# A change to a kernel

A Trainium2 kernel in Tile for eight cores. Each change is traced through the code before it is run; then its result is given, and at the end why.

## The inputs

From the reference program:

~~~python
D_MODEL = 1024
BATCH = 1
SEQ = 2048
DEPTH = 1
CHUNK = 64
MIX_WIDTH = D_MODEL
POOL_WIDTH = MIX_WIDTH // 2
POOL_WINDOWS = (2, 4, 8, 16)
POOL_GROUPS = len(POOL_WINDOWS)
POOL_GROUP_DIM = POOL_WIDTH // POOL_GROUPS
DN_WIDTH = MIX_WIDTH - POOL_WIDTH
DN_HEADS = 4
DN_HEAD_DIM = DN_WIDTH // DN_HEADS
CONV_K = 4
IN_COLS = POOL_WIDTH + 4 * DN_WIDTH + 2 * DN_HEADS
MEM_LEN = 256
XA_HEADS = 4
XA_HEAD_DIM = D_MODEL // XA_HEADS
D_FF = 4 * D_MODEL
EPS = 1e-6
kernel_name = "hymba_pool_gdn_memxattn_layer"
_drawn_inputs = setup_float32
def setup_float32(seed: int = 0) -> dict:
    key = jax.random.key(0)
    ks = jax.random.split(key, 24)
    def nrm(k, shape, scale):
        return jax.random.normal(k, shape, jnp.float32) * scale
    def gain(k, shape):
        return 1.0 + 0.05 * jax.random.normal(k, shape, jnp.float32)
    L = DEPTH
    return {
        "x": nrm(ks[0], (BATCH, SEQ, D_MODEL), 1.0),
        "mem": nrm(ks[1], (BATCH, MEM_LEN, D_MODEL), 1.0),
        "norm_mix_g": gain(ks[2], (L, D_MODEL)),
        "w_in": nrm(ks[3], (L, D_MODEL, IN_COLS), D_MODEL ** -0.5),
        "w_pool": nrm(ks[4], (L, POOL_GROUPS, POOL_GROUP_DIM, POOL_GROUP_DIM), POOL_GROUP_DIM ** -0.5),
        "pool_scale": gain(ks[5], (L, POOL_WIDTH)),
        "conv_w": nrm(ks[6], (L, CONV_K, 3 * DN_WIDTH), CONV_K ** -0.5),
        "a_log": jnp.log(jax.random.uniform(ks[7], (L, DN_HEADS), jnp.float32, 1.0, 16.0)),
        "dt_bias": 0.5 + 0.1 * jax.random.normal(ks[8], (L, DN_HEADS), jnp.float32),
        "dn_out_norm_g": gain(ks[9], (L, DN_HEAD_DIM)),
        "w_out": nrm(ks[10], (L, MIX_WIDTH, D_MODEL), MIX_WIDTH ** -0.5),
        "norm_xattn_g": gain(ks[11], (L, D_MODEL)),
        "mem_norm_g": gain(ks[12], (L, D_MODEL)),
        "w_xq": nrm(ks[13], (L, D_MODEL, D_MODEL), D_MODEL ** -0.5),
        "w_xk": nrm(ks[14], (L, D_MODEL, D_MODEL), D_MODEL ** -0.5),
        "w_xv": nrm(ks[15], (L, D_MODEL, D_MODEL), D_MODEL ** -0.5),
        "w_xo": nrm(ks[16], (L, D_MODEL, D_MODEL), D_MODEL ** -0.5),
        "norm_mlp_g": gain(ks[17], (L, D_MODEL)),
        "w_up": nrm(ks[18], (L, D_MODEL, D_FF), D_MODEL ** -0.5),
        "w_down": nrm(ks[19], (L, D_FF, D_MODEL), D_FF ** -0.5),
        "final_norm_g": gain(ks[20], (D_MODEL,)),
    }
def setup_float32(seed=0):
    import zlib
    import numpy as np
    out = dict(_drawn_inputs(seed))
    spreads = {}
    factors = {'dt_bias': 8.0,
     'dn_out_norm_g': 3.243,
     'norm_xattn_g': 8.0,
     'mem_norm_g': 8.0,
     'norm_mlp_g': 6.526}
    for name, (base, spread) in spreads.items():
        noise = np.random.default_rng([zlib.crc32(name.encode()), seed]).standard_normal(out[name].shape)
        drawn = base * np.exp(spread * noise) if base else spread * noise
        out[name] = __import__('jax').numpy.asarray(drawn.astype(out[name].dtype))
    for name, factor in factors.items():
        out[name] = (out[name] * factor).astype(out[name].dtype)
    return out
def setup_inputs():
    return {k: jnp.asarray(v).astype(jnp.bfloat16) for k, v in setup_float32(0).items()}
~~~

## The kernel

This version passes the check below. Parts that the changes do not touch are left out, as marked.

~~~python
import math
from collections import deque
from contextlib import ExitStack
import concourse.bass as bass
from concourse import mybir
from concourse.libnrt import PhysicalAddress, get_dma_mask_from_physical, logical_to_physical_core_id
AF = mybir.ActivationFunctionType
ALU = mybir.AluOpType
AX = mybir.AxisListType
BF = mybir.dt.bfloat16
F32 = mybir.dt.float32
HF = mybir.dt.float16
P = 128
NCORES = 8
ROWS = 256
HALO = 16
D = 1024
EPS = 1e-6
EXPLN, SILU = 6, 18
LEVELS = (2, 4, 8, 16, 32, 64)
GROUPS = [list(range(NCORES))]
# ... lines 22 to 33 left out
def mid(ap, n):
    a = ap.unsqueeze(1)
    return a.to_broadcast([a.shape[0], n, a.shape[2]])
# ... lines 37 to 39 left out
class Kernel:
    def __init__(self, tc, ins, outs, es):
        self.tc, self.nc, self.ins, self.out = tc, tc.nc, ins, outs[0]
        self.cp = es.enter_context(tc.sbuf_pool(name="const", bufs=1))
        self.wp = es.enter_context(tc.sbuf_pool(name="wts", bufs=6))
        self.keep = es.enter_context(tc.sbuf_pool(name="keep", bufs=1))
        self.np = es.enter_context(tc.sbuf_pool(name="norm", bufs=2))
        self.pp = es.enter_context(tc.psum_pool(name="ps", bufs=6))
        self.rr = 0
    def ps(self, shape, dtype=F32, tag="mm", bufs=None):
        return self.pp.tile(shape, dtype, tag=tag, name=tag, bufs=bufs or (6 if tag == "mm" else 2))
    def copy(self, out, in_, eng=None):
        if eng is None:
            self.rr ^= 1
            eng = "v" if self.rr else "s"
        if eng == "v":
            self.nc.vector.tensor_copy(out, in_)
        else:
            self.nc.scalar.copy(out, in_)
    def rstd_from(self, out, ss, scale, eps_tile, bias=0.0):
# ... lines 60 to 63 left out
    def load_w(self, name, col0, ncols, k0=0, nk=8, pool=None, after=None):
        nc = self.nc
        w = (pool or self.wp).tile([P, nk, ncols], BF, tag="w", name="w")
        src = self.ins[name][0][k0 * P:(k0 + nk) * P, col0:col0 + ncols]
        ld = nc.sync.dma_start(w[:], src.rearrange("(k p) n -> p k n", p=P))
        if after is not None:
            self.tc.add_manual_dep(self.raw_inst(ld), after.name, mybir.DependencyInfo(
                mybir.DependencyClass.Sync, mybir.DependencyReason.DATA), reason="exchange first")
        return w
    def build(self):
# ... lines 74 to 85 left out
        with tc.sbuf_pool(name="late", bufs=1, reuse_waits="tile") as self.ap, \
                tc.sbuf_pool(name="lsmall", bufs=2, reuse_waits="tile") as self.sp, \
                tc.sbuf_pool(name="lwts", bufs=3, reuse_waits="tile") as self.lw:
            with tc.manual_schedule(engines=ORDERED):
                self.tail()
    def act_set(self, i):
        nc = self.nc
        ld = nc.scalar.add_instruction(mybir.InstLoadActFuncSet(
            name=nc.get_next_instruction_name(), act_func_set_id=i, ins=[], outs=[]))
        ld = self.raw_inst(ld)
        for f in self.act_group:
            self.after(ld, f)
        self.act_load, self.act_group = ld, []
# ... lines 99 to 103 left out
    def act(self, out, in_, func, **kw):
        r = self.raw_inst(self.nc.scalar.activation(out, in_, func, **kw))
        self.after(r, self.act_load)
        self.act_group.append(r)
# ... lines 108 to 113 left out
    def bcast_load(self, name, n, pool=None, eng=None):
        t = (pool or self.cp).tile([P, n], BF, name="bc_" + name)
        src = self.ins[name]
        src = src[0:1, :] if len(src.shape) == 2 else src[:].unsqueeze(0)
        (eng or self.nc.gpsimd).dma_start(t[:], src.to_broadcast([P, n]))
        return t
    def load_inputs(self):
        nc, ins = self.nc, self.ins
        x = ins["x"]
        self.xt = self.ap.tile([P, 2, D], BF, name="xt")
# ... lines 124 to 130 left out
        for i in range(2):
            nc.sync.dma_start(self.xt[:, i, :], x[0, bass.ds(self.pid_s * ROWS + i * P, P), :])
        nc.sync.dma_start(self.w_ba[:], ins["w_in"][0][:, 2560:2568].rearrange("(k p) n -> p k n", p=P))
        self.dtb = self.bcast_load("dt_bias", 4, eng=nc.sync)
        self.alog = self.bcast_load("a_log", 4, eng=nc.sync)
        self.w_k = self.load_w("w_in", 1024, 512)
        self.gains = self.cp.tile([13, P], BF, name="gains")
# ... lines 138 to 147 stand in the diff
        self.w_xv = self.cp.tile([P, 8, P], BF, name="w_xv")
        nc.sync.dma_start(self.w_xk[:], ins["w_xk"][0].rearrange("(k p) n -> p k n", p=P))
        nc.sync.dma_start(self.w_xv[:], ins["w_xv"][0].rearrange("(k p) n -> p k n", p=P))
        self.w_pool = self.cp.tile([P, 4, P], BF, name="w_pool")
        nc.sync.dma_start(self.w_pool[:], ins["w_pool"][0].rearrange("g c d -> c g d"))
    def consts(self):
        nc, cp = self.nc, self.cp
        pool, vec = nc.gpsimd, nc.vector
        f = lambda name, shape, dt: cp.tile(shape, dt, name=name)
        self.eps = f("eps", [P, 1], F32)
        self.nb = f("nb", [P, 1], F32)
        self.nhalf = f("nhalf", [P, 1], F32)
        self.onesb = f("onesb", [P, P], BF)
# ... lines 161 to 176 left out
        def select(name, dt, op, pattern, base, mult, src=None):
# ... lines 178 to 182 left out
        self.pw = cp.tile([P, HALO], F32, name="pw")
# ... lines 184 to 199 left out
        pt = self.ps([P, 56], HF, tag="tp")
# ... lines 201 to 206 left out
        self.m_inc = cp.tile([P, P], HF, name="m_inc")
# ... lines 208 to 219 left out
    def make_diag(self, t, eng=None):
        for j in range(4):
            c = j * 12 + t
            (eng or self.nc.gpsimd).tensor_scalar(self.taps(t, j), self.ident[:], self.cwT[:, c:c + 1], None, ALU.mult)
    def late_consts(self):
        nc, cp = self.nc, self.cp
        self.cnt = cp.tile([P, 4, HALO], F32, name="cnt")
        for g, w in enumerate((2, 4, 8, 16)):
            t = cp.tile([P, HALO], F32, name="cn%d" % g)
            nc.gpsimd.tensor_scalar(t[:], self.rc[:], 1.0 / w, -1.0 / w, ALU.max, ALU.add)
            nc.gpsimd.tensor_scalar(self.cnt[:, g, :], t[:], self.oh[:, 0:1], 1.0 / w, ALU.mult, ALU.add)
    def late_gains(self):
        nc, cp = self.nc, self.cp
        gh = cp.tile([13, P], HF, name="gh")
        nc.vector.tensor_copy(gh[:], self.gains[:])
        pt = self.ps([P, 13], HF, tag="tp")
        nc.tensor.transpose(pt[:], gh[:], self.ident[:13, :13])
# ... lines 237 to 245 stand in the diff
        ss = self.np.tile([P, 1], F32, name="ss", tag="ss", bufs=6)
        junk = self.np.tile([P, D], BF, name="junk", tag="junk" + eng, bufs=1)
        if eng == "s":
            nc.scalar.activation(junk[:n, :cols], src, AF.Square, accum_out=ss[:n])
        else:
            nc.vector.tensor_tensor_reduce(out=junk[:n, :cols], in0=src, in1=src, scale=1.0, scalar=0.0,
                                           op0=ALU.mult, op1=ALU.add, accum_out=ss[:n])
        return ss
    def transposes(self, src, n=P, cut=4):
        pts = [self.ps([P, hi - lo, n], HF, tag="tp") for lo, hi in ((0, cut), (cut, 8))]
        for k in range(8):
            out = pts[0][:, k, :] if k < cut else pts[1][:, k - cut, :]
            self.nc.tensor.transpose(out, src[:n, k * P:(k + 1) * P], self.ident[:n, :n])
        return pts
    def norm_in(self):
        nc, npool = self.nc, self.np
        self.hT = hT = self.ap.tile([P, 8, HALO + ROWS], HF, name="hT")
# ... lines 263 to 270 stand in the diff
        ss0 = self.sumsq(x0)
        self.rstd_from(rs[0][:], ss0[:], 1.0 / D, self.eps)
        self.rstd_from(rs[2][:HALO], ssh[:HALO], 1.0 / D, self.eps)
        ss1 = self.sumsq(x1)
        self.rstd_from(rs[1][:], ss1[:], 1.0 / D, self.eps)
        hn = [npool.tile([P, D], HF, name="hn", tag="hn") for _ in range(2)]
        hnh = self.ap.tile([HALO, D], HF, name="hnh", tag="c_q")
        rh = small()
        nc.vector.tensor_scalar(hn[0][:], x0, rs[0][:], None, ALU.mult)
        nc.vector.tensor_tensor(rh[:HALO], rs[2][:HALO], self.notfirst[:HALO], ALU.mult)
# ... lines 281 to 294 stand in the diff
            nc.scalar.activation(out[:, k, :], pts[0][:, k, :], AF.Copy, scale=gT[:, k:k + 1])
        nc.vector.tensor_tensor(out[:, 3:8, :], pts[1][:], bc(gT[:, 3:8], [P, 5, P]), ALU.mult)
    def proj_ba(self):
# ... lines 298 to 306 left out
        for _ in range(n):
# ... lines 308 to 313 left out
    def flush(self):
        while self.units or self.pend:
            self.fill()
    def unit(self, pe, ev=None):
        self.units.append((pe, ev))
    def proj_mm(self, w, h):
        pr = self.ps([P, HALO + ROWS])
# ... lines 321 to 331 left out
    def raw_tile(self):
        return self.sp.tile([P, 2, HALO + ROWS], HF, name="raw", tag="raw", bufs=4)
    def proj_units(self, name):
        w, t0 = {"q": (self.w_q, 0), "v": (self.w_v, 8)}[name]
        dst = self.ap.tile([P, 4, ROWS], HF, name="c_" + name)
        self.cs[name] = dst
        raws, st = {}, {}
# ... lines 339 to 353 left out
    def z_units(self):
        nc, hT = self.nc, self.hT
        self.zs = self.ap.tile([P, 2, 512], HF, name="zs")
        st = {}
        def z(i):
            def pe():
                st[i] = self.ps([P, 512])
# ... lines 361 to 366 stand in the diff
        return [z(0), z(1)]
    def k_path(self):
        nc, sp = self.nc, self.sp
        for t_ in (6, 7):
            self.make_diag(t_)
        self.X = {(li, c): sp.tile([P, 4, P], HF, name="X", tag="X%d%d" % (li, c), bufs=1)
                  for li in range(6) for c in range(2)}
        for x in self.X.values():
# ... lines 375 to 381 stand in the diff
        kh = self.ap.tile([P, 4, ROWS], HF, name="h_k")
        raws = [self.raw_tile() for _ in range(2)]
        g = self.ap.tile([P, 2, 4], F32, name="g")
        self.beta = beta = self.ap.tile([P, 2, 4], F32, name="beta")
        t = lambda n, s=(P, 2, 4), d=F32: sp.tile(list(s), d, name=n, bufs=1)
        t1, t2, t3, ea = t("t1"), t("t2"), t("t3"), t("ea", (P, 4))
        def ev_raw(h, pr):
            self.copy(raws[h // 2][:, h % 2, :], pr[:], "sv"[h // 2])
        def silu_k(hp, pc):
            sl = slice(hp * 2, hp * 2 + 2)
            e = sp.tile([P, 2, ROWS], F32, name="esig", tag="esig", bufs=1)
            self.act(e[:], pc[:], AF.Exp, scale=-1.0)
            self.act(e[:], e[:], AF.Ln, bias=1.0)
            self.act(e[:], e[:], AF.Exp, scale=-1.0)
            def mul():
                nc.vector.tensor_tensor(ck[:, sl, :], pc[:], e[:], ALU.mult)
                sq = sp.tile([P, 2, ROWS], BF, name="sq", tag="sq", bufs=1)
                nc.vector.tensor_tensor(sq[:], ck[:, sl, :], ck[:, sl, :], ALU.mult)
                return sq
            return mul
        def norm_k(hp, sq):
            sl = slice(hp * 2, hp * 2 + 2)
            pq = self.ps([P, 2, ROWS])
            nc.tensor.matmul(pq[:], lhsT=self.onesb[:], rhs=sq[:], start=True, stop=True)
            ln = sp.tile([P, 2, ROWS], F32, name="lnq", tag="lnq", bufs=1)
            self.act(ln[:], pq[:], AF.Ln, bias=self.eps[:])
            rb = sp.tile([P, 2, ROWS], HF, name="rb", tag="rb", bufs=1)
            self.act(rb[:], ln[:], AF.Exp, scale=-0.5)
# ... lines 410 to 420 stand in the diff
        self.act(ea[:], self.alog[:], AF.Exp)
        nc.scalar.activation(t3[:], t2[:], AF.Abs)
        self.act(t3[:], t3[:], AF.Exp, scale=-1.0)
        self.act(t3[:], t3[:], AF.Ln, bias=1.0)
        nc.vector.tensor_scalar(t1[:], t1[:], 1.0, None, ALU.add)
        nc.vector.reciprocal(beta[:], t1[:])
        nc.vector.scalar_tensor_tensor(t2[:], t2[:], 0.0, t3[:], ALU.max, ALU.add)
        nc.vector.scalar_tensor_tensor(g[:], t2[:], -1.0, mid(ea[:], 2), ALU.mult, ALU.mult)
# ... lines 429 to 432 left out
        for c in range(2):
            gt = sp.tile([P, 2, 4, P], BF, name="gt", tag="gt%d" % c, bufs=1)
            gts.append(gt)
            for s in range(2):
                (nc.gpsimd if c else nc.vector).tensor_tensor(gt[:, s], mid(self.ut[:], 4), bc(ghl[:, s, c, :], [P, 4, P]),
                                                              ALU.mult)
        for c in range(2):
# ... lines 440 to 450 stand in the diff
        mul0 = silu_k(0, c0)
        p3 = self.proj_mm(self.w_k, 3)
        self.copy(raws[1][:, 1, :], p3[:], "v")
        pg = self.ps([P, 3, 8])
        for m, lt in enumerate((self.ut, self.sl, self.onesb)):
# ... lines 456 to 458 left out
        self.dt, self.egb = [], []
# ... lines 460 to 471 left out
        fin0 = norm_k(0, sq0)
        for t_ in (8, 9):
            self.make_diag(t_, nc.vector)
        sq1 = mul1()
# ... lines 476 to 486 stand in the diff
            pe = self.ps([P, 4, P])
            for s in range(2):
                nc.tensor.matmul(pe[:], lhsT=self.onesb[:], rhs=gts[c][:, s], start=(s == 0), stop=(s == 1))
            egb = self.ap.tile([P, 4, P], HF, name="egb%d" % c)
            self.act(egb[:], pe[:], AF.Exp)
            self.egb.append(egb)
        self.hat["k"] = kh
    def solve(self):
        nc, sp, apool = self.nc, self.sp, self.ap
        kh = self.hat["k"]
        C, H = (0, 1), range(4)
        cs = lambda c: slice(c * P, (c + 1) * P)
        LT, T, U, X = {}, {}, {}, {}
# ... lines 500 to 516 left out
            pt = self.ps([P, 4, P], HF, tag="tp")
# ... lines 518 to 523 left out
        def kprep(c):
            pk = self.ps([P, 4, P], HF, tag="tp")
# ... lines 526 to 530 left out
        def vprep(c):
            pv = self.ps([P, 4, P], HF, tag="tp")
# ... lines 533 to 535 left out
        for li, b in enumerate(LEVELS):
# ... lines 537 to 540 left out
            px, pt, pu = {}, {}, {}
# ... lines 542 to 550 left out
            for c in C:
                if b < 64:
                    pt[c] = self.ps([P, 4, 64])
                    nc.tensor.matmul(comp(pt[c]), lhsT=self.ident[:], rhs=half(T[c], 0), start=True, stop=False)
                    for h in H:
                        nc.tensor.matmul(pt[c][:, h, :], lhsT=U[c][:, h, :], rhs=hh(X[c], h, 0),
                                         start=False, stop=(h == 3))
                    nc.scalar.copy(half(T[c], 0), comp(pt[c]))
                pu[c] = self.ps([P, 4, 64])
                nc.tensor.matmul(comp(pu[c]), lhsT=self.ident[:], rhs=half(U[c], 1), start=True, stop=False)
                for h in H:
# ... lines 562 to 569 stand in the diff
                self.ei2 = []
                for c in C:
# ... lines 572 to 578 stand in the diff
    def transitions(self):
        nc, sp, apool = self.nc, self.sp, self.ap
        kdec, vk, U, vs = self.kdec, self.vk, self.U, self.cs["v"]
        C, H = (0, 1), range(4)
        cs = lambda c: slice(c * P, (c + 1) * P)
        ei2 = self.ei2
        uw2 = apool.tile([P, 2, 4, 2, P], HF, name="uw2", tag="uw2")
        uw = self.uw = {c: uw2[:, c] for c in C}
        for c in C:
            for hp in range(2):
                pw = self.ps([P, 2, 2, P])
# ... lines 590 to 600 left out
        AT = [apool.tile([P, 4, P], HF, name="AT%d" % c) for c in C]
        B = [apool.tile([P, 4, P], HF, name="B%d" % c) for c in C]
        self.A0, self.B0 = A, B[0]
        def mm4(lhs, rhs, ident_rhs=None):
            p = self.ps([P, 4, P])
            if ident_rhs is not None:
                nc.tensor.matmul(p[:], lhsT=self.ident[:], rhs=ident_rhs[:], start=True, stop=False)
            for h in H:
# ... lines 609 to 614 stand in the diff
        nc.scalar.copy(B[0][:], p[:])
        p = mm4(lambda h: uw[1][:, h, 1, :], lambda h: kdec[1][:, h, :])
        nc.vector.tensor_tensor(AT[1][:], ei2[1][:], p[:], ALU.subtract)
        p = mm4(lambda h: kdec[1][:, h, :], lambda h: uw[1][:, h, 0, :])
        nc.scalar.copy(B[1][:], p[:])
        self.fill()
        self.mine = apool.tile([P, 2, 2, 2, P], HF, name="abmine")
        p1 = mm4(lambda h: A[:, h, :], lambda h: AT[1][:, h, :])
        p2 = mm4(lambda h: AT[1][:, h, :], lambda h: B[0][:, h, :], B[1])
# ... lines 624 to 671 stand in the diff
        st = {}
        def unit(g):
            def pe():
                st[g] = self.proj_mm(self.w_pl, g)
            def ev():
                u = self.sp.tile([P, HALO + ROWS], F32, name="pu", tag="gt%d" % g if g < 2 else "pu%d" % g, bufs=1)
                self.copy(u[:], st[g][:], "s")
                self.pool_u[g] = u
            return pe, ev
        return [unit(g) for g in (3, 2, 1, 0)]
    def window(self, g, e):
        sp, W, w = self.sp, HALO + ROWS, 2 << g
        src, step = self.pool_u[g], 1
        while step < w:
            nx = sp.tile([P, W], F32, name="pw", tag="pw%d" % (g // 2))
            lo = 2 * step - 1
            e.tensor_tensor(nx[:, lo:W], src[:, lo:W], src[:, lo - step:W - step], ALU.add)
            src, step = nx, 2 * step
        u, pooled = self.pool_u[g], self.pooled
        f = sp.tile([P, HALO], F32, name="pf", tag="pf")
        e.tensor_tensor(f[:], src[:, HALO:2 * HALO], self.cnt[:, g, :], ALU.mult)
        e.tensor_tensor(pooled[:, g, 0:HALO], f[:], u[:, HALO:2 * HALO], ALU.subtract)
        if e is self.nc.vector:
            e.scalar_tensor_tensor(pooled[:, g, HALO:ROWS], src[:, 2 * HALO:W], 1.0 / w, u[:, 2 * HALO:W],
                                   ALU.mult, ALU.subtract)
        else:
            e.tensor_scalar(src[:, 2 * HALO:W], src[:, 2 * HALO:W], 1.0 / w, None, ALU.mult)
            e.tensor_tensor(pooled[:, g, HALO:ROWS], src[:, 2 * HALO:W], u[:, 2 * HALO:W], ALU.subtract)
    def attn(self, c):
        nc, H = self.nc, range(4)
        kh, qh = self.hat["k"], self.hat["q"]
        cs = slice(c * P, (c + 1) * P)
        pa = self.ps([P, 4, P])
        for h in H:
            nc.tensor.matmul(pa[:, h, :], lhsT=kh[:, h, cs], rhs=qh[:, h, cs], start=True, stop=True)
        self.attnT[c] = self.ap.tile([P, 4, P], HF, name="attnT%d" % c)
        nc.vector.tensor_tensor(self.attnT[c][:], pa[:], self.dt[c][:], ALU.mult)
    def out_map(self, c):
        nc, H = self.nc, range(4)
        p = self.ps([P, 4, P])
        for h in H:
            nc.tensor.matmul(p[:, h, :], lhsT=self.uw[c][:, h, 1, :], rhs=self.attnT[c][:, h, :], start=True, stop=True)
        self.qS[c] = self.sp.tile([P, 4, P], HF, name="qt%d" % c, tag="T%d" % c, bufs=1)
        nc.vector.tensor_tensor(self.qS[c][:], self.qg2[:, c], p[:], ALU.subtract)
    def out_map1(self):
        nc, H = self.nc, range(4)
        p = self.ps([P, 4, P])
        for h in H:
            nc.tensor.matmul(p[:, h, :], lhsT=self.A0[:, h, :], rhs=self.qS[1][:, h, :], start=True, stop=True)
        qa = self.sp.tile([P, 4, P], HF, name="qa1", tag="u1", bufs=1)
        nc.scalar.copy(qa[:], p[:])
        self.qt1, self.qS[1] = self.qS[1], qa
    def mem_stats(self):
        nc = self.nc
# ... lines 726 to 735 stand in the diff
        self.mhn = []
        for i in range(2):
            t = self.np.tile([P, D], HF, name="hn", tag="hn")
            self.nc.vector.tensor_scalar(t[:], self.mem[:, i, :], self.mrs[:, i:i + 1], None, ALU.mult)
            self.mhn.append(t)
    def mem_T(self, i):
        if i == 0:
            self.mT = self.ap.tile([P, 8, ROWS], HF, name="mT", tag="mA")
        self.gain_copy(self.mT[:, :, i * P:(i + 1) * P], self.transposes(self.mhn[i], cut=3), self.gmT)
# ... lines 745 to 764 stand in the diff
        for g in range(4):
            pm = self.ps([P, ROWS])
            nc.tensor.matmul(pm[:], lhsT=self.w_pool[:, g, :], rhs=self.pooled[:, g, :], start=True, stop=True)
            if g % 2:
                nc.scalar.activation(self.yT[:, g, :], pm[:], AF.Copy, scale=self.psT[:, g:g + 1])
            else:
                nc.vector.tensor_scalar(self.yT[:, g, :], pm[:], self.psT[:, g:g + 1], None, ALU.mult)
    def wout(self, i, j, half):
        nc = self.nc
        if half == 0:
            self.wph[i, j] = self.ps([P, 512])
        for k in range(half * 4, half * 4 + 4):
            nc.tensor.matmul(self.wph[i, j][:], lhsT=self.yT[:, k, i * P:(i + 1) * P], rhs=self.w_out[j][:, k, :],
                             start=(k == 0), stop=(k == 7))
    def scan(self):
        nc, sp = self.nc, self.sp
        C, H = (0, 1), range(4)
        self.w_out = [self.load_w("w_out", j * 512, 512) for j in range(2)]
        self.hx = self.keep.tile([P, 2, D], F32, name="hx")
        self.g_xa = self.ap.tile([P, D], BF, name="g_xa", tag="hT")
        nc.sync.dma_start(self.g_xa[:], self.ins["norm_xattn_g"][0:1, :].to_broadcast([P, D]))
        ab = [self.ab[:, pr].rearrange("p r (a h d) -> p r a h d", a=2, h=2) for pr in range(2)]
        pin = [self.ps([P, 2, P]) for _ in range(2)]
        self.wph = {}
        S = {(1, pr): ab[pr][:, 0, 1] for pr in range(2)}
        def step(r, pr):
            pS = self.ps([P, 2, P])
            nc.tensor.matmul(pS[:], lhsT=self.ident[:], rhs=ab[pr][:, r, 1], start=True, stop=False)
            for u in range(2):
# ... lines 794 to 811 stand in the diff
        for pr in range(2):
            pick(7, pr)
        Sin = self.ap.tile([P, 4, P], HF, name="Sin")
# ... lines 815 to 821 stand in the diff
                nc.tensor.matmul(po[c][:, h, :], lhsT=self.attnT[c][:, h, :], rhs=self.uw[c][:, h, 0, :],
                                 start=True, stop=False)
                if c == 1:
                    nc.tensor.matmul(po[c][:, h, :], lhsT=self.qt1[:, h, :], rhs=self.B0[:, h, :],
                                     start=False, stop=False)
                nc.tensor.matmul(po[c][:, h, :], lhsT=self.qS[c][:, h, :], rhs=Sin[:, h, :], start=False, stop=True)
# ... lines 828 to 833 stand in the diff
            nc.scalar.activation(scr[0][:], po[0][:, h, :], AF.Square, accum_out=so[0][:, h:h + 1])
        self.rstd_from(ro[0][:], so[0][:], 1.0 / P, self.eps)
        for h in H:
            nc.scalar.activation(scr[1][:], po[1][:, h, :], AF.Square, accum_out=so[1][:, h:h + 1])
        self.rstd_from(ro[1][:], so[1][:], 1.0 / P, self.eps)
        self.norms = [RowNorm(self, i) for i in C]
        for c in C:
            y = sp.tile([P, 4, P], HF, name="y", tag="raw", bufs=4)
            for h in H:
                nc.vector.scalar_tensor_tensor(y[:, h, :], po[c][:, h, :], ro[c][:, h:h + 1],
                                               self.zs[:, c, h * P:(h + 1) * P], ALU.mult, ALU.mult)
            pt = self.ps([P, 4, P], HF, tag="tp")
# ... lines 846 to 856 stand in the diff
        pieces = list(zip(bounds, bounds[1:]))
        with tc.collective(replica_groups=GROUPS, shared_outs=[e[:] for e in every], sems=len(pieces) + 1) as cc:
            passed = cc.remote_sem_update_broadcast(cc.sems[-1]).ins.remote_sem_inc()
            for arm in tc.SwitchCoreId([ENG.Pool]):
# ... lines 861 to 866 left out
                for sem, e, (lo, hi) in zip(cc.sems, every, pieces):
                    if rank:
                        cc.remote_dma(e[:, rank - 1, :], y[(lo, hi)][:], remote_sem=sem, pid=pa.pnc,
                                      routing_id=pa.rid, dma_engine_mask=masks[rank])
                    else:
                        cc.wait_inc(sem, sum(m.bit_count() for m in masks[1:]), acquire=[e[:]])
            cc.wait_inc(cc.sems[-1], passed, acquire=[every[-1][:]])
# ... lines 874 to 876 left out
    def tail(self):
        nc, sp, apool = self.nc, self.sp, self.ap
        w_xq = [self.load_w("w_xq", j * 512, 512, after=self.scan_started if j else None) for j in range(2)]
        w_xo = [self.load_w("w_xo", j * 512, 512) for j in range(2)]
        g_ml = self.bcast_load("norm_mlp_g", D, apool, nc.sync)
        g_fi = self.bcast_load("final_norm_g", D, apool, nc.sync)
        w_up = [self.load_w("w_up", j * 512, 512, pool=self.lw if j % 3 == 0 else None) for j in range(8)]
        w_dn = [self.load_w("w_down", 0, D, k0=4 * j, nk=4, pool=self.lw if j % 3 == 0 else None) for j in range(8)]
# ... lines 885 to 891 stand in the diff
            for m in range(4):
                for k in range(8):
                    nc.tensor.matmul(pq[:, m, :], lhsT=w_xq[m2][:, k, m * P:(m + 1) * P], rhs=nT[:, k, R[i]],
                                     start=(k == 0), stop=(k == 7))
            self.copy(qT[:, m2 * 4:m2 * 4 + 4, R[i]], pq[:], "sv"[m2])
        def scores(i, hps=(0, 1)):
            if 0 in hps:
                pS[i] = (sp.tile([P, 4, 256], HF, name="pr", tag="pr"), sp.tile([P, 4], F32, name="sm", tag="sm"),
                         sp.tile([P, 4], F32, name="mx", tag="mx"))
            pr, sm, mx = pS[i]
            for hp in hps:
# ... lines 903 to 911 left out
                for u in range(2):
                    hh = hp * 2 + u
                    self.act(pr[:, hh, :], p[:, u, :], AF.Exp, scale=1.0 / 16.0, bias=mx[:, hh:hh + 1],
                             accum_out=sm[:, hh:hh + 1])
        def soft(i):
            pr, sm, _ = pS[i]
# ... lines 918 to 925 left out
                pt = self.ps([P, 4, P], HF, tag="tp")
# ... lines 927 to 931 left out
        def attend(i, pT):
            for m2 in range(2):
# ... lines 934 to 939 left out
                self.copy(oT[:, m2 * 4:m2 * 4 + 4, R[i]], po[:], "v" if i == 0 else "sv"[m2])
        xo_ps = {}
        def xo(i, j, ks=range(8)):
# ... lines 943 to 945 left out
            for k in ks:
                nc.tensor.matmul(ph[:], lhsT=oT[:, k, R[i]], rhs=w_xo[j][:, k, :], start=(k == 0), stop=(k == 7))
# ... lines 948 to 954 stand in the diff
        scores(0)
        xq(1, 0)
# ... lines 957 to 966 left out
        attend(1, pT1)
        xo(0, 1, range(4, 8))
# ... lines 969 to 975 stand in the diff
        def up(ms, rows):
            n = rows.stop - rows.start
            pu = self.ps([P, len(ms), n])
            for u, m in enumerate(ms):
                for k in range(8):
                    nc.tensor.matmul(pu[:, u, :], lhsT=w_up[m // 4][:, k, m % 4 * P:(m % 4 + 1) * P],
                                     rhs=nT2[:, k, rows], start=(k == 0), stop=(k == 7))
# ... lines 983 to 996 left out
        every = [[apool.tile([P, NCORES - 1, hi - lo], BF, name="every%d_%d" % (i, lo)) for lo, hi in zip(b, b[1:])]
# ... lines 998 to 1011 left out
class RowNorm:
# ... lines 1013 to 1017 left out
    def add(self, j, psum, res=None):
        if j == 0:
            self.start(2)
        self.add_cols(j, j * 512, (j + 1) * 512, psum, res)
    def add_cols(self, j, lo, hi, psum, res=None):
# ... lines 1023 to 1025 left out
        junk = k.np.tile([P, D], BF, name="junk", tag="junks", bufs=1)
        nc.scalar.activation(junk[:, sl], self.h[:, sl], AF.Square, accum_out=self.ss[:, j:j + 1])
    def rstd(self):
        k, nc = self.k, self.k.nc
        s1 = k.np.tile([P, 1], F32, name="s1", tag="rs", bufs=8)
        rs = k.np.tile([P, 1], F32, name="rs", tag="rs", bufs=8)
        nc.vector.tensor_reduce(s1[:], self.ss[:], axis=AX.X, op=ALU.add)
        k.rstd_from(rs[:], s1[:], 1.0 / D, k.eps)
        return rs
    def scale_cols(self, g, bounds):
        rs, y = self.rstd(), {}
        for lo, hi in zip(bounds, bounds[1:]):
            t = self.k.sp.tile([P, hi - lo], BF, name="yout", tag="yout%d" % len(bounds), bufs=len(bounds) - 1)
# ... lines 1039 to 1047 stand in the diff
            nc.vector.scalar_tensor_tensor(self.hn[:, sl], self.h[:, sl], rs[:], g[:, sl], ALU.mult, ALU.mult)
    def to(self, outT):
        k, nc = self.k, self.k.nc
        for j in range(2):
            pt = k.ps([P, 4, P], HF, tag="tp")
            for c in range(4):
                nc.tensor.transpose(pt[:, c, :], self.hn[:, (j * 4 + c) * P:(j * 4 + c + 1) * P], k.ident[:])
            k.copy(outT[:, j * 4:j * 4 + 4, :], pt[:], "sv"[j])
~~~

## The check

Each version is built for the chip and then run in the instruction-level simulator with its race detector on. The run must end, and the outputs must be finite and agree with the reference within bounds. A version can fail by a data race, a semaphore race, a deadlock, NaN or inf, wrong values, a read of memory that it has not written, or a refusal by the build. The simulator fills memory that was never written with NaN and refuses most reads of bytes that still belong to an earlier tile. Tile gives a tile its slot at its first write; tiles of one tag take their slots in the order in which the code first writes them, while other ready work may be reordered; a deadlock over slots is found when the kernel is built. The race detector takes semaphore waits and drains, with what follows from them, as order. Queue order serves between TensorE's matmuls and transposes, except in the row-tile case below; on another engine it does not order a compute instruction's write after an earlier compute instruction's read, whatever the distance. It also counts as data races, when nothing orders them, two engines on one PSUM bank and 32-partition quadrant, reads included; two matmuls from different row tiles of one tiling mode into one bank and quadrant; and two Pool instructions in which different Q7 cores both read or both write the same 16 partitions, the cores being counted from each operand's start partition. A wait on an engine's compute instruction covers its earlier compute instructions. Most reads of SBUF or PSUM bytes last written under another tensor's name are refused, padding included.

## Change 1, to the kernel above

~~~diff
--- before.py
+++ after.py
@@ -138,10 +138,10 @@
         nc.sync.dma_start(self.gains[0:8, :], ins["mem_norm_g"][0].rearrange("(g p) -> g p", p=P))
         nc.sync.dma_start(self.gains[8:12, :], ins["pool_scale"][0].rearrange("(g p) -> g p", p=P))
         nc.sync.dma_start(self.gains[12:13, :], ins["dn_out_norm_g"][0:1, :])
-        self.w_v = self.load_w("w_in", 1536, 512)
         self.mem = self.ap.tile([P, 2, D], BF, name="mem", tag="mA")
         nc.sync.dma_start(self.mem[:], ins["mem"][0].rearrange("(i p) d -> p i d", p=P))
         self.w_pl = self.load_w("w_in", 0, 512)
+        self.w_v = self.load_w("w_in", 1536, 512)
         self.w_q = self.load_w("w_in", 512, 512)
         self.w_z = self.load_w("w_in", 2048, 512)
         self.w_xk = self.cp.tile([P, 8, P], BF, name="w_xk")
@@ -237,9 +237,10 @@
         gT = cp.tile([P, 13], F32, name="gT")
         nc.vector.tensor_copy(gT[:], pt[:])
         self.gmT, self.psT, self.goT = gT[:, 0:8], gT[:, 8:12], gT[:, 12:13]
-    def pick_consts(self):
-        self.ohI = self.cp.tile([P, 8, P], HF, name="ohI")
-        for r in range(1, 8):
+    def pick_consts(self, li):
+        if li == 4:
+            self.ohI = self.cp.tile([P, 8, P], HF, name="ohI")
+        for r in range(1, 5) if li == 4 else range(5, 8):
             self.nc.vector.tensor_scalar(self.ohI[:, r, :], self.ident[:], self.oh[:, r:r + 1], None, ALU.mult)
     def sumsq(self, src, n=P, eng="s", cols=D):
         nc = self.nc
@@ -263,8 +264,7 @@
         x0, x1 = self.xt[:, 0, :], self.xt[:, 1, :]
         small = lambda: npool.tile([P, 1], F32, name="rs", tag="rs", bufs=8)
         warm = self.ps([P, 512])
-        for _ in range(30):
-            nc.tensor.matmul(warm[:, 0:P], lhsT=self.onesb[:], rhs=self.onesb[:], start=True, stop=True)
+        self.warm(warm, 30)
         rs = [small() for _ in range(3)]
         ssh = self.sumsq(self.xh[:], HALO, eng="v")
         self.make_diag(4, nc.vector)
@@ -281,14 +281,20 @@
         nc.vector.tensor_scalar(hnh[:], self.xh[:], rh[:HALO], None, ALU.mult)
         gT = self.cwT[:, 48:56]
         pts = self.transposes(hn[0], cut=3)
+        self.warm(warm, 3)
         self.gain_copy(hT[:, :, HALO:HALO + P], pts, gT)
         nc.vector.tensor_scalar(hn[1][:], x1, rs[1][:], None, ALU.mult)
         ph = self.ps([P, 8, HALO], HF)
         for k in range(8):
             nc.tensor.transpose(ph[:, k, :], hnh[:, k * P:(k + 1) * P], self.ident[:HALO, :HALO])
+        self.warm(warm, 8)
         pts = self.transposes(hn[1], cut=3)
+        self.warm(warm, 6)
         nc.vector.tensor_tensor(hT[:, :, 0:HALO], ph[:], bc(gT, [P, 8, HALO]), ALU.mult)
         self.gain_copy(hT[:, :, HALO + P:], pts, gT)
+    def warm(self, t, n):
+        for _ in range(n):
+            self.nc.tensor.matmul(t[:, 0:P], lhsT=self.onesb[:], rhs=self.onesb[:], start=True, stop=True)
     def gain_copy(self, out, pts, gT):
         nc = self.nc
         for k in range(3):
@@ -361,6 +367,7 @@
                 for k in range(8):
                     nc.tensor.matmul(st[i][:], lhsT=hT[:, k, HALO + i * P:HALO + (i + 1) * P],
                                      rhs=self.w_z[:, k, :], start=(k == 0), stop=(k == 7))
+                return st[i]
             def ev():
                 self.act(self.zs[:, i, :], st[i][:], AF.Silu)
             return pe, ev
@@ -375,7 +382,6 @@
             nc.gpsimd.memset(x[:], 0.0)
         self.late_consts()
         self.make_diag(5, nc.vector)
-        self.mem_stats()
         self.units, self.pend = deque(), None
         self.cs, self.hat = {}, {}
         ck = self.ap.tile([P, 4, ROWS], HF, name="c_k")
@@ -410,11 +416,11 @@
             return lambda: nc.vector.tensor_tensor(kh[:, sl, :], ck[:, sl, :], rb[:], ALU.mult)
         p0 = self.proj_mm(self.w_k, 0)
         p1 = self.proj_mm(self.w_k, 1)
+        self.mem_stats()
         ev_raw(0, p0)
         self.proj_ba()
         p2 = self.proj_mm(self.w_k, 2)
         self.copy(raws[0][:, 1, :], p1[:], "v")
-        self.late_gains()
         b8, a8 = self.ba[:, :, 0:4], self.ba[:, :, 4:8]
         nc.vector.tensor_tensor(t2[:], a8, mid(self.dtb[:], 2), ALU.add)
         self.act(t1[:], b8, AF.Exp, scale=-1.0)
@@ -440,11 +446,12 @@
             dtb = self.ap.tile([P, 4, P], HF, name="dtb%d" % c)
             nc.gpsimd.tensor_tensor(dtb[:], mid(self.m_str[:], 4), bc(beta[:, c, :], [P, 4, P]), ALU.mult)
             self.DTb.append(dtb)
-        for t_ in (10, 11, 0, 1):
+        for t_ in (10, 11):
             self.make_diag(t_)
         vu, qu, zu, pu = self.proj_units("v"), self.proj_units("q"), self.z_units(), self.pool_units()
-        order = [vu[0], vu[1], vu[2], vu[4], vu[3], vu[6], pu[0], pu[1], pu[2], pu[3],
-                 qu[0], qu[1], qu[2], qu[4], qu[3], qu[6], zu[0], zu[1]]
+        order = [pu[0], pu[1], vu[0], vu[1], vu[2], vu[3], vu[4], vu[6], pu[2], pu[3],
+                 qu[0], qu[1], qu[2], qu[4], qu[3], qu[6], zu[0]]
+        self.z1 = zu[1]
         self.units.extend(order)
         c0 = self.conv_mm(raws[0], 4, 0)
         ev_raw(2, p2)
@@ -476,11 +483,14 @@
         self.fill()
         fin0()
         self.fill()
-        norm_k(1, sq1)()
+        fin1 = norm_k(1, sq1)
+        self.window(3, nc.gpsimd)
+        fin1()
         for c in range(2):
             nc.vector.tensor_tensor(self.DTb[c][:], self.dt[c][:], self.DTb[c][:], ALU.mult)
         self.fill()
         self.eg = self.ap.tile([P, 3, 2, 4], F32, name="eg")
+        self.window(2, nc.gpsimd)
         self.mem_rstd()
         self.act(self.eg[:], pg[:].rearrange("p m (c h) -> p m c h", c=2), AF.Exp)
         for c in range(2):
@@ -562,8 +572,12 @@
                     nc.tensor.matmul(pu[c][:, h, :], lhsT=X[c][:, h, :], rhs=hh(U[c], h, 1),
                                      start=False, stop=(h == 3))
                 self.copy(half(U[c], 1), comp(pu[c]), "vs"[c])
-            if li in (0, 1):
-                self.make_diag(2 + li, nc.vector)
+            if li < 4:
+                self.make_diag((0, 1, 2, 3)[li], nc.vector)
+            else:
+                self.pick_consts(li)
+            if li == 0:
+                self.late_gains()
             if li in (1, 2):
                 kprep(li - 1)
             if li == 3:
@@ -572,7 +586,8 @@
                     ei = apool.tile([P, 4, P], HF, name="ei%d" % c)
                     nc.gpsimd.tensor_tensor(ei[:], mid(self.ident[:], 4), bc(self.eg[:, 2, c, :], [P, 4, P]), ALU.mult)
                     self.ei2.append(ei)
-                self.window(3, nc.gpsimd)
+                for c in C:
+                    nc.gpsimd.tensor_tensor(self.dt[c][:], self.dt[c][:], mid(self.m_inc[:], 4), ALU.mult)
             if li in (3, 4):
                 vprep(li - 3)
         self.U = U
@@ -609,6 +624,8 @@
                 nc.tensor.matmul(p[:, h, :], lhsT=lhs(h), rhs=rhs(h), start=ident_rhs is None,
                                  stop=(ident_rhs is None or h == 3))
             return p
+        for g in (1, 0):
+            self.window(g, nc.gpsimd)
         p = mm4(lambda h: kdec[0][:, h, :], lambda h: uw[0][:, h, 1, :])
         nc.vector.tensor_tensor(A[:], ei2[0][:], p[:], ALU.subtract)
         p = mm4(lambda h: kdec[0][:, h, :], lambda h: uw[0][:, h, 0, :])
@@ -624,48 +641,55 @@
         for pr in range(2):
             nc.scalar.copy(self.mine[:, pr, 0], p1[:, pr * 2:pr * 2 + 2, :])
             nc.vector.tensor_copy(self.mine[:, pr, 1], p2[:, pr * 2:pr * 2 + 2, :])
-    def broadcast(self, every, mine):
-        with self.tc.collective(replica_groups=GROUPS, shared_outs=[every], sems=1) as cc:
-            (recv,) = cc.sems
-            inc = cc.remote_dma_broadcast_einops(every, mine, remote_sem=recv, repeat="R p f -> S p R f")
-            cc.wait_inc(recv, inc, acquire=[every])
+    def broadcast(self, pairs):
+        with self.tc.collective(replica_groups=GROUPS, shared_outs=[e for e, _ in pairs], sems=len(pairs)) as cc:
+            incs = [cc.remote_dma_broadcast_einops(e, m, remote_sem=sem, repeat="R p f -> S p R f")
+                    for sem, (e, m) in zip(cc.sems, pairs)]
+            for sem, inc, (e, _) in zip(cc.sems, incs, pairs):
+                cc.wait_inc(sem, inc, acquire=[e])
     def exchange(self):
         nc, sp, apool, hT = self.nc, self.sp, self.ap, self.hT
         C, H = (0, 1), range(4)
         cs = lambda c: slice(c * P, (c + 1) * P)
         self.ab = apool.tile([P, 2, 8, 4 * P], HF, name="aball", tag="big")
-        for pr in range(2):
-            self.broadcast(self.ab[:, pr], self.mine[:, pr].rearrange("p a h d -> p (a h d)"))
-        self.window(2, nc.gpsimd)
-        self.pick_consts()
-        for g in (1, 0):
-            self.window(g, nc.vector)
+        self.broadcast([(self.ab[:, pr], self.mine[:, pr].rearrange("p a h d -> p (a h d)")) for pr in range(2)])
+        cq = self.cs["q"]
+        self.flush()
+        self.hat["q"] = apool.tile([P, 4, ROWS], HF, name="h_q")
         self.mem_scale()
-        self.flush()
-        self.act_set(EXPLN)
-        cq = self.cs["q"]
-        qh = apool.tile([P, 4, ROWS], HF, name="h_q")
-        self.hat["q"] = qh
-        pq = []
+        sqs, self.pq = [], []
         for hp in range(2):
             s2 = cq[:, hp * 2:hp * 2 + 2, :]
-            sq = sp.tile([P, 2, ROWS], BF, name="sq", tag="sq", bufs=1)
+            sq = sp.tile([P, 2, ROWS], BF, name="sq", tag="sq", bufs=2)
             nc.vector.tensor_tensor(sq[:], s2, s2, ALU.mult)
+            sqs.append(sq)
+        self.act_set(EXPLN)
+        for i in range(2):
+            self.mem_T(i)
+        for sq in sqs:
             p = self.ps([P, 2, ROWS])
             nc.tensor.matmul(p[:], lhsT=self.onesb[:], rhs=sq[:], start=True, stop=True)
-            pq.append(p)
-        for hp in range(2):
-            ln = sp.tile([P, 2, ROWS], F32, name="lnq", tag="lnq", bufs=1)
-            self.act(ln[:], pq[hp][:], AF.Ln, bias=self.eps[:])
-            rb = sp.tile([P, 2, ROWS], HF, name="rb", tag="rb", bufs=1)
-            self.act(rb[:], ln[:], AF.Exp, scale=-0.5, bias=self.nb[:])
-            nc.vector.tensor_tensor(qh[:, hp * 2:hp * 2 + 2, :], cq[:, hp * 2:hp * 2 + 2, :], rb[:], ALU.mult)
+            self.pq.append(p)
         self.qg2 = apool.tile([P, 2, 4, P], HF, name="qg2", tag="c_q")
-        for c in C:
-            dti = self.dt[c]
-            nc.vector.tensor_tensor(dti[:], dti[:], mid(self.m_inc[:], 4), ALU.mult)
-            nc.vector.tensor_tensor(self.qg2[:, c], qh[:, :, cs(c)], self.egb[c][:], ALU.mult)
         self.attnT, self.qS = {}, {}
+    def q_norm(self, hp):
+        nc, sp = self.nc, self.sp
+        cq, qh = self.cs["q"], self.hat["q"]
+        ln = sp.tile([P, 2, ROWS], F32, name="lnq", tag="lnq", bufs=1)
+        self.act(ln[:], self.pq[hp][:], AF.Ln, bias=self.eps[:])
+        rb = sp.tile([P, 2, ROWS], HF, name="rb", tag="rb", bufs=1)
+        self.act(rb[:], ln[:], AF.Exp, scale=-0.5, bias=self.nb[:])
+        nc.vector.tensor_tensor(qh[:, hp * 2:hp * 2 + 2, :], cq[:, hp * 2:hp * 2 + 2, :], rb[:], ALU.mult)
+    def q_gate(self, c):
+        self.nc.vector.tensor_tensor(self.qg2[:, c], self.hat["q"][:, :, c * P:(c + 1) * P], self.egb[c][:], ALU.mult)
+    def z_late(self):
+        nc, sp = self.nc, self.sp
+        pz = self.z1[0]()
+        e = sp.tile([P, 512], F32, name="ez", tag="esig", bufs=1)
+        self.act(e[:], pz[:], AF.Exp, scale=-1.0)
+        self.act(e[:], e[:], AF.Ln, bias=1.0)
+        self.act(e[:], e[:], AF.Exp, scale=-1.0)
+        nc.vector.tensor_tensor(self.zs[:, 1, :], pz[:], e[:], ALU.mult)
     def pool_units(self):
         self.pool_u = {}
         self.pooled = self.ap.tile([P, 4, ROWS], HF, name="pooled")
@@ -726,10 +750,8 @@
         self.mss = self.cp.tile([P, 2], F32, name="mss")
         self.mrs = self.cp.tile([P, 2], F32, name="mrs")
         for i in range(2):
-            junk = self.np.tile([P, D], BF, name="junk", tag="junkv", bufs=1)
-            src = self.mem[:, i, :]
-            nc.vector.tensor_tensor_reduce(out=junk[:], in0=src, in1=src, scale=1.0, scalar=0.0,
-                                           op0=ALU.mult, op1=ALU.add, accum_out=self.mss[:, i:i + 1])
+            junk = self.np.tile([P, D], BF, name="junk", tag="junks", bufs=1)
+            nc.scalar.activation(junk[:], self.mem[:, i, :], AF.Square, accum_out=self.mss[:, i:i + 1])
     def mem_rstd(self):
         self.rstd_from(self.mrs[:], self.mss[:], 1.0 / D, self.eps)
     def mem_scale(self):
@@ -745,20 +767,20 @@
     def mem_k(self):
         nc, mT = self.nc, self.mT
         self.kvmine = mine = self.ap.tile([P, 512], HF, name="kvmine")
-        pk = self.ps([P, 256])
+        pk = self.ps([P, 256], tag="tp")
         for k in range(8):
             nc.tensor.matmul(pk[:], lhsT=self.w_xk[:, k, :], rhs=mT[:, k, :], start=(k == 0), stop=(k == 7))
         self.copy(mine[:, 0:256], pk[:], "s")
     def mem_v(self):
         nc, mT, mine = self.nc, self.mT, self.kvmine
-        pv = self.ps([P, 2, P])
+        pv = self.ps([P, 2, P], tag="tp")
         for i in range(2):
             for k in range(8):
                 nc.tensor.matmul(pv[:, i, :], lhsT=mT[:, k, i * P:(i + 1) * P], rhs=self.w_xv[:, k, :],
                                  start=(k == 0), stop=(k == 7))
-        self.copy(mine[:, 256:512], pv[:].rearrange("p i d -> p (i d)"), "v")
+        self.copy(mine[:, 256:512], pv[:].rearrange("p i d -> p (i d)"), "s")
         self.kv = self.keep.tile([P, 8, 512], HF, name="kvall")
-        self.broadcast(self.kv[:], mine[:])
+        self.broadcast([(self.kv[:], mine[:])])
     def pool_out(self):
         nc = self.nc
         self.yT = self.keep.tile([P, 8, ROWS], HF, name="yT")
@@ -794,18 +816,22 @@
                 nc.tensor.matmul(pS[:, u, :], lhsT=ab[pr][:, r, 0, u, :], rhs=S[r, pr][:, u, :],
                                  start=False, stop=(u == 1))
             t = sp.tile([P, 2, P], HF, name="S", tag="S%d" % pr, bufs=3)
-            c = (nc.scalar.copy if pr else nc.vector.tensor_copy)(t[:], pS[:])
+            c = (nc.scalar.copy if pr and r > 2 else nc.vector.tensor_copy)(t[:], pS[:])
             if (r, pr) == (1, 1):
                 self.scan_started = self.raw_inst(c)
             S[r + 1, pr] = t[:]
         def pick(r, pr):
             nc.tensor.matmul(pin[pr][:], lhsT=self.ohI[:, r, :], rhs=S[r, pr], start=(r == 1), stop=(r == 7))
-        extra = deque([self.pool_out, lambda: self.mem_T(0), lambda: (self.attn(0), self.attn(1)),
-                       lambda: (self.mem_T(1), self.out_map(0), self.out_map(1)), self.mem_k,
-                       lambda: (self.out_map1(), self.mem_v())])
+        def both(*fs):
+            return lambda: [f() for f in fs]
+        extra = deque([both(lambda: self.q_norm(0), self.pool_out), both(lambda: self.q_norm(1)),
+                       both(lambda: self.q_gate(0), lambda: self.q_gate(1), lambda: self.attn(0), lambda: self.attn(1)),
+                       self.z_late, both(lambda: self.out_map(0), lambda: self.out_map(1)), self.out_map1])
+        step(1, 0)
         for r in range(1, 7):
-            for pr in range(2):
-                step(r, pr)
+            if r < 6:
+                step(r + 1, 0)
+            step(r, 1)
             for pr in range(2):
                 pick(r, pr)
             extra.popleft()()
@@ -815,7 +841,6 @@
         nc.vector.tensor_copy(Sin[:, 0:2], pin[0][:])
         nc.scalar.copy(Sin[:, 2:4], pin[1][:])
         self.wout(0, 0, 0)
-        self.wout(0, 1, 0)
         po = [self.ps([P, 4, P]) for c in C]
         for c in C:
             for h in H:
@@ -828,6 +853,7 @@
         so = [sp.tile([P, 4], F32, name="so", tag="so") for c in C]
         ro = [sp.tile([P, 4], F32, name="ro", tag="ro") for c in C]
         scr = [sp.tile([P, P], BF, name="scr", tag="scr%d" % c, bufs=1) for c in C]
+        self.wout(0, 1, 0)
         self.wout(1, 0, 0)
         self.wout(1, 1, 0)
         for h in H:
@@ -846,11 +872,22 @@
             for h in H:
                 nc.tensor.transpose(pt[:, h, :], y[:, h, :], self.ident[:])
             nc.scalar.activation(self.yT[:, 4:8, c * P:(c + 1) * P], pt[:], AF.Copy, scale=self.goT)
-        for c in C:
-            for j in range(2):
-                self.wout(c, j, 1)
-                self.norms[c].add(j, self.wph[c, j], self.xt[:, c, :])
-            self.norms[c].scale(self.g_xa)
+            if c == 0:
+                self.mem_k()
+        na, nb = self.norms
+        self.nT = self.keep.tile([P, 8, ROWS], HF, name="nT")
+        def add(c, j):
+            self.wout(c, j, 1)
+            self.norms[c].add(j, self.wph[c, j], self.xt[:, c, :])
+        add(0, 0)
+        add(0, 1)
+        rs = na.rstd()
+        self.mem_v()
+        add(1, 0)
+        na.scale(self.g_xa, rs)
+        add(1, 1)
+        na.to(self.nT[:, :, 0:P])
+        nb.scale(self.g_xa)
     def to_root(self, i, y, every, bounds):
         nc, tc = self.nc, self.tc
         o = self.out[0].rearrange("(r i p) d -> i p r d", i=2, p=P)[i]
@@ -885,7 +922,7 @@
         h = self.hx
         R = [slice(i * P, (i + 1) * P) for i in range(2)]
         new = lambda name, dt=HF, tag=None: apool.tile([P, 8, ROWS], dt, name=name, tag=tag or name)
-        nT, qT, oT = new("nT"), new("qT"), new("oT")
+        nT, qT, oT = self.nT, new("qT"), new("oT")
         pS, prn = {}, {}
         def xq(i, m2):
             pq = self.ps([P, 4, P])
@@ -948,7 +985,6 @@
             if 7 in ks:
                 self.norms[i].add(j, ph)
         na, nb = self.norms
-        na.to(nT[:, :, R[0]])
         xq(0, 0)
         xq(0, 1)
         nb.to(nT[:, :, R[1]])
@@ -969,7 +1005,7 @@
         na.scale(g_ml)
         xo(1, 0)
         xo(1, 1, range(4))
-        nT2 = new("nT2", tag="nT")
+        nT2 = new("nT2")
         na.to(nT2[:, :, R[0]])
         xo(1, 1, range(4, 8))
         aT = apool.tile([P, 32, ROWS], BF, name="aT")
@@ -1039,9 +1075,9 @@
             self.k.nc.vector.scalar_tensor_tensor(t[:], self.h[:, lo:hi], rs[:], g[:, lo:hi], ALU.mult, ALU.mult)
             y[(lo, hi)] = t
         return y
-    def scale(self, g):
+    def scale(self, g, rs=None):
         k, nc = self.k, self.k.nc
-        rs = self.rstd()
+        rs = rs or self.rstd()
         self.hn = k.np.tile([P, D], HF, name="hn", tag="hn")
         for j in range(2):
             sl = slice(j * 512, (j + 1) * 512)
~~~

### Trace

1. Hunks in diff order.
- Loads: `w_v` moves behind `mem` and `w_pl` (tag "w", 6 slots).
- `pick_consts(li)` writes `ohI` rows 1-4, then 5-7.
- `norm_in`: more `warm` matmuls into one mm bank.
- `z`'s `pe` returns its tile.
- `mem_stats` moves and runs on ScalarE (tag "junks"); `late_gains` moves to `solve`.
- Taps 0, 1 leave `k_path`; unit order starts with `pu[0], pu[1]`; `zu[1]` is kept out as `z1`.
- Windows 3, 2 move to `k_path`, windows 1, 0 to `transitions`, all on Pool.
- `solve`: taps 0-3, `pick_consts`, and `dt *= m_inc` on Pool.
- `broadcast` takes pairs, one collective, one semaphore per pair.
- `exchange`: `sq` with `bufs=2`, `mem_T` moved in; new `q_norm`, `q_gate`, `z_late`.
- `mem_k`/`mem_v`: PSUM tag "tp", ScalarE evacuation.
- `scan`: chain 0 a step ahead, new extras, later `wout`, `mem_k`, `mem_v`; `nT` in `keep`.
- `tail`: `nT` taken over, `nT2` gets its own tag; `scale` takes `rs`.

2. Loads. The "w" tiles are `w_k, w_pl, w_v, w_q, w_z` (5), then `w_out` twice. The sixth fits; the seventh needs one release, and `w_k` is finished in `k_path`. `w_z` now lives until `z_late`, but `w_out` does not need its slot. Later `tail` loads can take those of `w_pl`, `w_v` and `w_q`, then `w_z`. No cycle.

3. `warm`. All its matmuls are `start=True, stop=True` into columns 0:P of one bank, nobody reads them, and TensorE order is enough. In `norm_in` only `warm` and `ph` hold mm. Closed.

4. Are the windows traced after their `pool_u` exists? `order` begins `pu[0]` (g=3), `pu[1]` (g=2). Before `window(3)` stand at least two `self.fill()`; before `window(2)` a third. If one fill issues one pe and the previous ev, fill 2 sets `pool_u[3]` and fill 3 sets `pool_u[2]`: just enough. The body of `fill` is left out. `cnt` is written by `late_consts()` earlier in `k_path`. For windows 1 and 0, `pu[2], pu[3]` sit at positions 8, 9 as before; the fills in `solve` are left out. The Pool branch uses `tensor_scalar` and `tensor_tensor` on SBUF only, which is legal, and each Q7 core stays in its own partitions.

5. Taps. `make_diag((0, 1, 2, 3)[li], nc.vector)` comes at levels 0 to 3, while the q convolutions start near position 14 of the units. About three visible fills in `k_path` and some per level put them late, but those lines are unseen; no printed line shows a read before the write.

6. `pick_consts`: li=4 allocates and writes rows 1 to 4, li=5 rows 5 to 7. `pick` reads r=1..7. All written.

7. `dt`. The product with `m_inc` follows `DTb = dt * DTb` in `k_path` and precedes `attn`. It is in place on Pool, in SBUF, and Tile orders it. `late_gains` at level 0 precedes its readers `mem_T`, `pool_out` and `goT`. `mem_stats` reads `mem` after its DMA and writes `mss` before `mem_rstd`.

8. `broadcast`. Two DMAs, each with its own `cc.sems` entry and its own `inc`, then two waits, each acquiring its own `e`. The zips have equal length 2 (or 1 for `kv`). The rule that each in-flight DMA should have its own semaphore, which the Trainium skill's DMA page gives, is kept.

9. Exchange, `sq`. `k_path` asks tag "sq" with `bufs=1`, `exchange` with `bufs=2`. Does the pool take the larger? With two slots, VectorE writes both `sq`, then TensorE does the eight transposes of `mem_T(0)`, those of `mem_T(1)`, and both matmuls: no cycle. With one slot and ordered queues, `sq[1]` would wait for the first matmul, which stands behind `mem_T(1)`, whose "tp" slots wait for a VectorE `gain_copy` behind `sq[1]`: a cycle. All other printed tags repeat one count (`raw` 4, `rs` 8, `gt` 1). Which value the pool takes is not on the page; this stays a risk, either D or H.

10. `mT` shares tag "mA" with `mem`; `mem_scale` reads `mem` on VectorE before `gain_copy` writes `mT`. `mhn` fills both "hn" slots, freed by the transposes before `na.scale` needs one. Fine.

11. Does `g_xa` overwrite `hT` before `z_late` reads it? `self.g_xa = self.ap.tile(..., tag="hT")` and its `nc.sync.dma_start` stand at the head of `scan`, while `z_late` reads `hT` in extra 4. A tile's release depends on all its accessors, so the DMA waits for the z matmuls. Do those wait for something behind it on the sync queue? They need `w_z` and `hT`, and TensorE before them needs `ab`, whose broadcast is traced earlier; `w_out` is loaded before `g_xa`. `w_xq` and later loads stand behind, but only `tail` uses them. `g_xa` itself is read only by `na.scale` and `nb.scale`, after the loop. A delay, not a cycle.

12. Scan indices. `step(1, 0)`; r=1: `step(2,0)`, `step(1,1)`, picks 1; r=2: `step(3,0)`, `step(2,1)`, picks 2; r=6: only `step(6,1)`. Chain 0 reaches S7 at r=5. At r=2, S2, S3 and S4 of chain 0 are live: 3 slots. At r=3 S5 takes S2's, whose last reader `pick(2, 0)` is earlier. `scan_started` is still set at (1,1).

13. mm banks. At r=1: `pq0, pq1, pS(1,0), pS(2,0), pS(1,1), pin0` make 6; `pin1` needs `pS(1,0)`, which a VectorE copy earlier in order frees. `pool_out` then has two banks beside `pq` and `pin`. After the loop: `wph00, po0, po1, wph01, wph10, wph11` are 6 once `pin` is copied to `Sin`. Exactly full, and `add` evacuates without a new mm tile.

14. Extras: six entries for r=1..6. q_norm 0 and 1 precede q_gate and `attn`; `qg2` (tag "c_q") is first written after the last read of `cq`. `out_map` precedes `out_map1`. `yT` exists from r=1.

15. `z_late`: `pz * exp(-ln(1 + exp(-pz)))` is silu; the functions belong to the set chosen by `act_set(EXPLN)`, after the `Silu` of z(0) in `flush`. `ez` is 512 fp32, as "esig" was. `zs[:, 1]` is written before `y` of c=1.

16. "tp" order: pt(0), pk, pt(1), pv, then two of `na.to`. Each is evacuated by work standing before the next need; pk and pv are 1 KiB fp32, inside a bank. `mem_v`'s two groups use `start` one after the other, the first finished before the second opens.

17. `nT` in `keep`, written by `na.to` for rows 0:P and by `nb.to` in `tail` before rows R[1] are read. `nT2` has its own tag. Growth is about 4 KiB and 1 KiB; the total cannot be formed. `rs or self.rstd()` takes an existing tile.

18. Weighing. Ordering, slots and indices close on the printed lines. The riskiest new access is `z_late`'s read of `hT` after `g_xa` claims its tag; the release rule on all accessors closes it. What remains open is the mixed `bufs` of "sq" and the unseen fills. The forecast is a pass, with a deadlock or refusal over "sq" as the main alternative.

Verdict before the run: it passes the check (chance of passing: 63 in 100).

### Result

The version was refused by the build.

~~~text
AssertionError: In a pool, same tags must have the same bufs, align_bytes and offset, but bufs 2 != 1 or align_bytes 32 != 32 or offset None != None for sq
~~~

## Trying a fix

Step 9 of the trace found it: `silu_k` asks tag `sq` with `bufs=1`, and the changed `exchange` asks `bufs=2`. In the message 2 is the new request and 1 the standing one; both alignments are 32 and both offsets None. `silu_k` must ask for 2 as well.

~~~diff
--- before.py
+++ after.py
@@ -402,5 +402,5 @@
             def mul():
                 nc.vector.tensor_tensor(ck[:, sl, :], pc[:], e[:], ALU.mult)
-                sq = sp.tile([P, 2, ROWS], BF, name="sq", tag="sq", bufs=1)
+                sq = sp.tile([P, 2, ROWS], BF, name="sq", tag="sq", bufs=2)
                 nc.vector.tensor_tensor(sq[:], ck[:, sl, :], ck[:, sl, :], ALU.mult)
                 return sq
~~~

Both printed requests for `sq` now ask for two slots, so the assertion closes, and the two squares in `exchange` can both be written before `mem_T`, without step 9's cycle. The other printed tags keep one count each. The extra slot costs 1 KiB per partition, beside 4 KiB for `nT` in `keep`; the space total rests on left-out lines. A second fault in the new scan order could have been hidden, but its printed indices and banks close. Chance of passing: 70 in 100.

The patched version was refused by the build.

~~~text
ValueError: Not enough space for pool "esmall" with 42.53125 kb per partition, max_allocated=0 in MemoryType.SB. There was 39.375 kb per partition left
Pool allocated at kernel.py:76
~~~

### A second try, on top of the first

The first cause held: the `sq` assertion is gone, and a space fault that it hid now shows. Pool `esmall`, likely the early `self.sp`, needs 42.53125 KiB per partition; 39.375 KiB are left, so 3.15625 KiB are missing. The second `sq` slot adds 1 KiB to that demand. The change's `nT` in `keep`, 8 x 256 two-byte elements, takes 4 KiB from the space left. The two together are 5 KiB, against 1.84375 KiB spare before. Giving up the `sq` slot would not be enough. `nT` has to cross into `tail`, so it stays in `keep`, but it need not have bytes of its own. `yT` there has the same shape and dtype. Its last printed reader is `wout(1, 1, 1)`, in `add(1, 1)`, before `na.to` first writes `nT`. Tag `yT` lets `nT` follow it.

~~~diff
--- before.py
+++ after.py
@@ -876,5 +876,5 @@
                 self.mem_k()
         na, nb = self.norms
-        self.nT = self.keep.tile([P, 8, ROWS], HF, name="nT")
+        self.nT = self.keep.tile([P, 8, ROWS], HF, name="nT", tag="yT")
         def add(c, j):
             self.wout(c, j, 1)
~~~

The 4 KiB return, so 43.375 KiB stand against 42.53125 KiB, a margin of 0.84375 KiB. As with `hT` and `g_xa`, the name serves as the tag. The copies in `na.to` wait for the last `wout`, which stands earlier on TensorE and waits for nothing behind it, so no cycle appears. `nT2` takes the late bytes that `nT` had. A further early pool, or a fault in the scan order not yet run, is the remaining risk. Chance of passing: 74 in 100.

The patched version passed the check.

The run confirms both patches together: the counts for `sq` agree, the early pools fit, and no deadlock or race shows; nothing was run on a chip. The first hunk was run alone before, and the space fault showed; the second was never run alone. Neither run shows that `esmall` is `self.sp`, a guess at left-out lines. The second try's 1 KiB share of the demand and its 1.84375 KiB spare before rest on that guess; that returning the 4 KiB of `nT` is enough is what the run bears out. The patch cures the fault and keeps the whole change. The copies into `nT` now also wait for the last reads of `yT`, which stand before their transposes on TensorE anyway.

## Why change 1 failed

Two rules decide the case. The first is the message's own: within one pool, every request for a tag gives the same `bufs`, `align_bytes` and `offset`; here only `bufs` differs. Before the change `exchange` asked for one slot, as `mul()` in `silu_k` does, and that agreement protected the lines.

The second is space. A pool is given its bytes per partition when the kernel is built, out of what the pools that are open beside it leave. A tag costs its slot count times its largest tile. `keep` is opened in `__init__` and stays open, so a tile with a tag of its own there is paid for during the early phase too, even if it is first written at the end of `scan`. Before the change `nT` was a tile of `tail`'s own pool "late" and cost the early pools nothing. Two tiles whose uses do not overlap can share a tag and so its bytes.

On a chip. The build refuses this version, so no program exists and nothing reaches a chip.

The trace in hindsight. Step 9 found the pair of lines and quoted both counts, but left open whether "the pool takes the larger". It then followed a deadlock for one slot, a case the builder never reaches. Step 18 named a refusal as an alternative and still forecast a pass, at 63.

The printed code leaned the other way. As step 9 itself noted, the other repeated tags keep one count. A disagreement introduced by the diff, in one pool and under one tag, deserved the heaviest weight. The deadlock of step 9 is not in the patched version, whose "sq" has two slots.

Step 17 touched the second fault: it gave the growth as about 4 KiB and 1 KiB and said that the total cannot be formed. That was a fair limit, since the pool lines are left out, but step 18 then dropped it from what remains open. Step 18 called `z_late`'s read of `hT` the riskiest new access; the mixed count and the unweighed space were what the build refused.

To carry over. When a change alters `bufs` at one request for a tag, find every other request for that tag in the same pool and check that the counts are equal, since the build asserts it rather than taking the larger; the same holds for `align_bytes` and `offset`. When it moves a tile into a pool that stays open longer, count its bytes in every phase, and look there for a tile whose last use comes before the new one's first write.
